# Feed-forward up phase and token-wise norm: the first two activations are deferred into the later pair steps, and the norm steps are rescheduled

A Trainium2 kernel in Tile, reviewed for correctness before it was run.

## The reference

~~~python
import math
import jax, jax.numpy as jnp
from jax import lax
import numpy as np
D_MODEL = 1024
BATCH = 1
SEQ = 1024
DEPTH = 2
DEC_BATCH = 1
DEC_SEQ = 32
PAST_LEN = 128
CHUNK = 64
N_A = DEPTH // 2
N_B = DEPTH - N_A
D_MIX = D_MODEL
CONV_W = 3
N_HEADS = 16
HEAD_DIM = D_MODEL // N_HEADS
D_ATT = N_HEADS * HEAD_DIM
D_FF = 2816
Q_BLOCK = 128
EPS = 1e-6
kernel_name = "yoco_shortconv_fox_convffn_step"
def _rmsnorm(x, g):
    xf = x.astype(jnp.float32)
    y = xf * lax.rsqrt(jnp.mean(xf * xf, axis=-1, keepdims=True) + EPS)
    return (y * g.astype(jnp.float32)).astype(x.dtype)
def _causal_dwconv(x, ctx, w):
    T = x.shape[1]
    xp = jnp.concatenate([ctx.astype(x.dtype), x], axis=1)
    y = xp[:, 0:T] * w[0]
    for i in range(1, CONV_W):
        y = y + xp[:, i:i + T] * w[i]
    return y, xp[:, T:]
def _mixer_a(h, ctx, w_in, conv_w, w_out):
    gb, gc, u = jnp.split(h @ w_in, 3, axis=-1)
    z, new_ctx = _causal_dwconv(gc * u, ctx, conv_w)
    return (gb * z) @ w_out, new_ctx
def _conv_ffn(h, ctx, w_up, conv_w, w_down):
    up = h @ w_up
    upc, new_ctx = _causal_dwconv(up, ctx, conv_w)
    g, v = jnp.split(upc, 2, axis=-1)
    return (jax.nn.silu(g) * v) @ w_down, new_ctx
def _fox_attend(q, k, v, cq, ck, qpos, kpos):
    s = jnp.einsum('bqhd,bkhd->bhqk', q, k).astype(jnp.float32) * (HEAD_DIM ** -0.5)
    s = s + jnp.swapaxes(cq, 1, 2)[..., :, None] - jnp.swapaxes(ck, 1, 2)[..., None, :]
    mask = kpos[None, :] <= qpos[:, None]
    s = jnp.where(mask, s, -jnp.inf)
    p = jax.nn.softmax(s, axis=-1)
    return jnp.einsum('bhqk,bkhd->bqhd', p.astype(v.dtype), v)
def _fox_mix(q, k_all, v_all, logf_all):
    B, T = q.shape[0], q.shape[1]
    Tk = k_all.shape[1]
    c = jnp.cumsum(logf_all.astype(jnp.float32), axis=1)
    cq = c[:, Tk - T:]
    kpos = jnp.arange(Tk)
    qpos = jnp.arange(Tk - T, Tk)
    if T % Q_BLOCK == 0:
        nb = T // Q_BLOCK
        qb = jnp.moveaxis(q.reshape(B, nb, Q_BLOCK, N_HEADS, HEAD_DIM), 1, 0)
        cqb = jnp.moveaxis(cq.reshape(B, nb, Q_BLOCK, N_HEADS), 1, 0)
        pb = qpos.reshape(nb, Q_BLOCK)
        ob = lax.map(lambda a: _fox_attend(a[0], k_all, v_all, a[1], c, a[2], kpos), (qb, cqb, pb))
        return jnp.moveaxis(ob, 0, 1).reshape(q.shape)
    return _fox_attend(q, k_all, v_all, cq, c, qpos, kpos)
def _trunk(x, sa, sf, past_k, past_v, past_logf,
           a_norm, w_a_in, a_conv_w, w_a_out, kv_norm, w_kv, b_f, b_norm, w_q, w_o,
           ffn_norm, w_ffn_up, ffn_conv_w, w_ffn_down, final_norm):
    B, T, _ = x.shape
    new_sa, new_sf = [], []
    k_new = v_new = logf_new = None
    k_all = v_all = logf_all = None
    for l in range(DEPTH):
        if l < N_A:
            y, st = _mixer_a(_rmsnorm(x, a_norm[l]), sa[l], w_a_in[l], a_conv_w[l], w_a_out[l])
            new_sa.append(st)
        else:
            j = l - N_A
            if j == 0:
                kvf = _rmsnorm(x, kv_norm) @ w_kv
                k_new = kvf[..., :D_ATT].reshape(B, T, N_HEADS, HEAD_DIM)
                v_new = kvf[..., D_ATT:2 * D_ATT].reshape(B, T, N_HEADS, HEAD_DIM)
                logf_new = jax.nn.log_sigmoid(kvf[..., 2 * D_ATT:].astype(jnp.float32)
                                              + b_f.astype(jnp.float32))
                if past_k is None:
                    k_all, v_all, logf_all = k_new, v_new, logf_new
                else:
                    k_all = jnp.concatenate([past_k.astype(k_new.dtype), k_new], axis=1)
                    v_all = jnp.concatenate([past_v.astype(v_new.dtype), v_new], axis=1)
                    logf_all = jnp.concatenate([past_logf.astype(jnp.float32), logf_new], axis=1)
            q = (_rmsnorm(x, b_norm[j]) @ w_q[j]).reshape(B, T, N_HEADS, HEAD_DIM)
            o = _fox_mix(q, k_all, v_all, logf_all)
            y = o.reshape(B, T, D_ATT) @ w_o[j]
        x = x + y
        f, st = _conv_ffn(_rmsnorm(x, ffn_norm[l]), sf[l], w_ffn_up[l], ffn_conv_w[l], w_ffn_down[l])
        new_sf.append(st)
        x = x + f
    return (_rmsnorm(x, final_norm), jnp.stack(new_sa), jnp.stack(new_sf),
            k_new, v_new, logf_new.astype(x.dtype))
def setup_inputs(seed: int = 0) -> dict:
    key = jax.random.key(seed)
    ks = jax.random.split(key, 24)
    f32 = jnp.float32
    nrm = lambda k, shape, s: jax.random.normal(k, shape, f32) * s
    gain = lambda k, shape: 1.0 + 0.01 * jax.random.normal(k, shape, f32)
    w_kv = nrm(ks[9], (D_MODEL, 2 * D_ATT + N_HEADS), D_MODEL ** -0.5)
    w_kv = w_kv.at[:, 2 * D_ATT:].multiply(0.1)
    return {
        "x_prompt": nrm(ks[0], (BATCH, SEQ, D_MODEL), 1.0),
        "x_sample": nrm(ks[1], (DEC_BATCH, DEC_SEQ, D_MODEL), 1.0),
        "state_conv_a": nrm(ks[2], (N_A, DEC_BATCH, CONV_W - 1, D_MIX), 1.0),
        "state_ffn_conv": nrm(ks[3], (DEPTH, DEC_BATCH, CONV_W - 1, 2 * D_FF), 1.0),
        "cache_k": nrm(ks[4], (DEC_BATCH, PAST_LEN, N_HEADS, HEAD_DIM), 1.0),
        "cache_v": nrm(ks[5], (DEC_BATCH, PAST_LEN, N_HEADS, HEAD_DIM), 1.0),
        "cache_logf": jax.nn.log_sigmoid(4.0 + 0.1 * jax.random.normal(ks[6], (DEC_BATCH, PAST_LEN, N_HEADS), f32)),
        "a_norm": gain(ks[7], (N_A, D_MODEL)),
        "w_a_in": nrm(ks[8], (N_A, D_MODEL, 3 * D_MIX), D_MODEL ** -0.5),
        "a_conv_w": nrm(ks[10], (N_A, CONV_W, D_MIX), CONV_W ** -0.5),
        "w_a_out": nrm(ks[11], (N_A, D_MIX, D_MODEL), D_MIX ** -0.5),
        "kv_norm": gain(ks[12], (D_MODEL,)),
        "w_kv": w_kv,
        "b_f": 4.0 + 0.1 * jax.random.normal(ks[13], (N_HEADS,), f32),
        "b_norm": gain(ks[14], (N_B, D_MODEL)),
        "w_q": nrm(ks[15], (N_B, D_MODEL, D_ATT), D_MODEL ** -0.5),
        "w_o": nrm(ks[16], (N_B, D_ATT, D_MODEL), D_ATT ** -0.5),
        "ffn_norm": gain(ks[17], (DEPTH, D_MODEL)),
        "w_ffn_up": nrm(ks[18], (DEPTH, D_MODEL, 2 * D_FF), D_MODEL ** -0.5),
        "ffn_conv_w": nrm(ks[19], (DEPTH, CONV_W, 2 * D_FF), CONV_W ** -0.5),
        "w_ffn_down": nrm(ks[20], (DEPTH, D_FF, D_MODEL), D_FF ** -0.5),
        "final_norm": gain(ks[21], (D_MODEL,)),
    }
def reference(x_prompt, x_sample, state_conv_a, state_ffn_conv, cache_k, cache_v, cache_logf,
              a_norm, w_a_in, a_conv_w, w_a_out, kv_norm, w_kv, b_f, b_norm, w_q, w_o,
              ffn_norm, w_ffn_up, ffn_conv_w, w_ffn_down, final_norm):
    weights = (a_norm, w_a_in, a_conv_w, w_a_out, kv_norm, w_kv, b_f, b_norm, w_q, w_o,
               ffn_norm, w_ffn_up, ffn_conv_w, w_ffn_down, final_norm)
    Bp = x_prompt.shape[0]
    sa0 = jnp.zeros((N_A, Bp, CONV_W - 1, D_MIX), x_prompt.dtype)
    sf0 = jnp.zeros((DEPTH, Bp, CONV_W - 1, 2 * D_FF), x_prompt.dtype)
    y_prompt, p_conv_a, p_ffn_conv, p_k, p_v, p_logf = _trunk(
        x_prompt, sa0, sf0, None, None, None, *weights)
    y_sample, s_conv_a, s_ffn_conv, s_k, s_v, s_logf = _trunk(
        x_sample, state_conv_a, state_ffn_conv, cache_k, cache_v, cache_logf, *weights)
    return (y_prompt, y_sample, p_conv_a, p_ffn_conv, p_k, p_v, p_logf,
            s_conv_a, s_ffn_conv, s_k, s_v, s_logf)
_drawn_inputs = setup_inputs
def setup_inputs(seed=0):
    import zlib
    import numpy as np
    out = dict(_drawn_inputs(seed))
    spreads = {}
    factors = {'cache_logf': 200.0,
     'a_norm': 3.829,
     'kv_norm': 157.76,
     'b_norm': 200.0,
     'ffn_norm': 26.765,
     'final_norm': 163.425,
     'cache_k': 29.063,
     'cache_v': 37.474}
    for name, (base, spread) in spreads.items():
        noise = np.random.default_rng([zlib.crc32(name.encode()), seed]).standard_normal(out[name].shape)
        drawn = base * np.exp(spread * noise) if base else spread * noise
        out[name] = __import__('jax').numpy.asarray(drawn.astype(out[name].dtype))
    for name, factor in factors.items():
        out[name] = (out[name] * factor).astype(out[name].dtype)
    return out
~~~

## The kernel before

This version passed the check below.

Parts that the change does not touch are left out, as marked.

~~~python
from contextlib import ExitStack, contextmanager
from itertools import zip_longest
import numpy as np
import concourse.bass as bass
import concourse.bacc as bacc
import concourse.tile as tile
from concourse import mybir
from concourse.bass_utils import run_bass_kernel_spmd
from concourse.masks import make_identity
F32 = mybir.dt.float32
BF = mybir.dt.bfloat16
F32R = mybir.dt.float32r
AF = mybir.ActivationFunctionType
OP = mybir.AluOpType
D = 1024
SEQ = 1024
DEC = 32
PAST = 128
HEADS = 16
HD = 64
DFF = 2816
EPS = 1e-6
TT = SEQ + DEC
S0 = SEQ
PAD = 2
TC = TT + PAD
CA = ((0, 384), (384, 768), (768, TT))
LO, HI = slice(0, 64), slice(64, 128)
HALF = ((LO, HI), (HI, LO))
CH = ((0, 352), (352, 704), (704, TT))
HALVES = ((0, TT // 2), (TT // 2, TT))
HB = TT // 2
QB = HB // 2
SIDE = TT // 12
WID = TT + 2 * PAD
ENDS = tuple((i, i + TT // 4) for i in range(0, TT, TT // 4))
NK = D // 128
NF = DFF // 128
NP = HEADS // 2
SLOTS = 20
UPSLOTS = 14
NEG = -3.0e38
ORDER = (0, 2, 1, 3)
BANKS = dict(d=(3, 512), s=(2, 1024), o=(1, 512))
UPBANKS = dict(d=(2, 512), p=(3, 1024))
WIDE = ''.join(t * n for t, (n, _) in BANKS.items())
AHEAD = 30
MATMULS = 6
# ... lines 49 to 53 left out
class InOrder:
    def __init__(self, tc, engine):
        self.tc, self.engine = tc, engine
    def __getattr__(self, name):
        f = getattr(self.engine, name)
        return lambda *a, **k: self.tc.keep_in_program_order(f(*a, **k))
class Strict:
    def __init__(self, tc, nc):
# ... lines 62 to 65 left out
class Net:
    def __init__(self, ctx, tc, a):
        self.tc, self.nc, self.a = tc, tc.nc, a
        self.xp = ctx.enter_context(tc.tile_pool(name="xp", bufs=3 * NK))
        self.wp = ctx.enter_context(tc.tile_pool(name="wp", bufs=4))
        self.cp = ctx.enter_context(tc.tile_pool(name="cp", bufs=1))
        self.sm = ctx.enter_context(tc.tile_pool(name="sm", bufs=2))
        self.dr = ctx.enter_context(tc.tile_pool(name="dr", bufs=1, space=bass.MemoryType.DRAM))
        self.wide = True
        self.turn = 0
        self.xd = [[self.dr.tile([128, HB], F32, name=f"xd{m}{i}") for i in range(2)] for m in range(NK)]
        self.last = []
        self.ready = []
        self.jobs, self.due, self.step = [], {}, 0
    @contextmanager
    def strict(self):
        nc, self.nc = self.nc, Strict(self.tc, self.nc)
        yield
        self.nc = nc
    def at(self, steps, fn):
        self.due.setdefault(self.step + steps, []).append(fn)
    def job(self, fn, cost=0.5, wait=0, label=None):
        self.jobs.append((self.step + wait, cost, fn, label))
    def until(self, label):
        while label and any(j[3] == label for j in self.jobs):
            self.jobs.pop(0)[2]()
    def tick(self, room=1.0):
        self.step += 1
        for fn in self.due.pop(self.step, ()):
            fn()
        while self.jobs and room > 0 and self.jobs[0][0] <= self.step:
            _, cost, fn, _ = self.jobs.pop(0)
            fn()
            room -= cost
    def finish(self):
        while self.due:
# ... lines 102 to 105 left out
    def keep(self, name, shape=None, dt=F32):
        return self.xp.tile(shape or [128, TT], dt, name=name, tag="x")
    def slot(self, name, shape=None, dt=F32, tag="slot", bufs=None):
        return self.ph.tile(shape or [128, TT], dt, name=name, tag=tag, **({"bufs": bufs} if bufs else {}))
# ... lines 110 to 112 left out
    def phase(self, bufs, temps=("slot", None), banks=BANKS):
        self.temps, self.banks, self.rtag = temps, banks, ("slot", None) if temps[0] == "slot" else ("rs", 1)
        with (self.tc.tile_pool(name="ph", bufs=bufs) as self.ph,
              self.tc.tile_pool(name="ps", bufs=1, space=bass.MemoryType.PSUM) as self.ps):
# ... lines 117 to 126 left out
    def bank(self, tag):
        n, w = self.banks[tag]
        return self.ps.tile([128, w], F32, name="pb_" + tag, tag=tag, bufs=n)
    def dbank(self):
        if not self.wide or self.banks is UPBANKS:
            return self.bank("d")
        tag = WIDE[self.turn % len(WIDE)]
# ... lines 134 to 144 left out
    def const(self, name, src, shape):
        t = self.cp.tile(shape, F32, name=name)
        self.nc.sync.dma_start(t, src)
        return t
    def consts(self):
        nc, a = self.nc, self.a
        self.gain = self.const("gain", a["gains"], [128, 6, NK])
        self.kq = self.cp.tile([128, 2, NK], F32, name="kq")
        nc.vector.tensor_copy(self.kq[:, 0], self.gain[:, 2])
        nc.vector.tensor_scalar(self.kq[:, 1], self.gain[:, 3], HD ** -0.5, None, op0=OP.mult)
        self.ident = self.cp.tile([128, 128], F32, name="ident")
        make_identity(nc, self.ident)
        self.ones = self.cp.tile([128, 128], F32, name="ones")
        nc.vector.memset(self.ones, 1.0)
        self.epst = self.cp.tile([128, 1], F32, name="epst")
        nc.vector.memset(self.epst, EPS)
    def staged(self, src, raw=None):
        nc = self.nc
        raw = raw or self.wp.tile([128, NK, 128], F32, name="wraw", bufs=1)
        nc.sync.dma_start(raw, src.rearrange("p (k c) -> p k c", c=128))
        h, l = (self.wp.tile([128, NK, 128], F32R, name=n, tag="w") for n in ("wh", "wl"))
        self.ready.append((h, l))
        yield
        self.nc.scalar.activation(h, raw, AF.Copy)
# ... lines 169 to 171 left out
    def weights(self, src, gain=None, keep=False, cuts=((0, 8),)):
        nc = self.nc
        raw = self.wp.tile([128, NK, 128], F32, name="wraw", bufs=1)
        src = src.rearrange("p (k c) -> p k c", c=128)
        for i, j in cuts:
            nc.sync.dma_start(raw[:, i:j], src[:, i:j])
        if gain is not None:
            n = 128 // len(gain)
            for i, g in enumerate(gain):
                cs = slice(i * n, (i + 1) * n)
                nc.gpsimd.tensor_mul(raw[:, :, cs], raw[:, :, cs], g[:, :, None].to_broadcast([128, NK, n]))
        h, l = (self.keep(n, [128, NK, 128], F32R) if keep else self.wp.tile([128, NK, 128], F32R, name=n, tag="w")
# ... lines 184 to 188 left out
    def split(self, src, name, gain=None, keep=True, cuts=((slice(0, TT), slice(0, TT)),)):
        nc = self.nc
        h, l = ((self.keep if keep else self.slot)(name + i, dt=F32R) for i in "hl")
        for d, p in cuts:
            if gain is None:
                self.high = nc.scalar.activation(h[:, d], src[:, p], AF.Copy)
                nc.vector.tensor_sub(l[:, d], src[:, p], h[:, d].bitcast(F32))
# ... lines 196 to 216 left out
    def unit(self, src, xs, dst, before=0):
# ... lines 218 to 220 left out
        if self.fresh:
            for t, c in zip(self.outer(w, xs, CH), CH):
                for p, d in spread(c, before):
                    nc.scalar.activation(dst[:, d], t[:, p.start - c[0]:p.stop - c[0]], AF.Copy)
            self.raws.append((dst, before))
            self.fresh -= 1
            if not self.fresh:
# ... lines 228 to 239 left out
    def square_add(self, x, acc, m, hurry=False):
        nc = self.nc
        n = x.shape[-1]
        if m == 0:
            nc.scalar.activation(acc, x, AF.Square)
            return lambda: None
        sq = self.temp("sq")[:, :n]
        nc.scalar.activation(sq, x, AF.Square)
        return lambda: (nc.vector if hurry or m == NK - 1 else nc.gpsimd).tensor_add(acc, acc, sq)
    def rstd(self, acc, cuts=CH):
        out = self.rs = self.slot("rstd", None, F32, *self.rtag)
# ... lines 251 to 254 left out
    def rstd_steps(self, acc, out, c, own=False):
# ... lines 256 to 263 left out
        e, w, r = (self.sm.tile([SIDE, n], F32, name="n" + k, tag="n" + k, bufs=2) for k in "ewr")
# ... lines 265 to 281 left out
    def tokenwise(self, weight, acts, x, scale, units=(), lag=False):
        g, hurry = len(acts), not units
        banks, wide = self.singles(self.spare()), self.singles()
        acc, out = self.keep("acc"), self.keep("rstd")
        def add(ps, m, c, cs):
            self.nc.vector.tensor_add(x[m][:, cs], x[m][:, cs], ps)
            self.at(1, self.square_add(x[m][:, cs], acc[:, cs], m, hurry))
            if not hurry:
                i = c[0] // HB
                self.nc.sync.dma_start(self.xd[m][i][:, c[0] - i * HB:c[1] - i * HB], x[m][:, cs])
        self.b = {n: [None] * (NK // 2) for n in ("11", "12", "21", "22", "t1", "t2", "t3", "t4")}
        for c in ENDS:
            cs, n = slice(*c), c[1] - c[0]
            early = [next(wide)[:, :n] for _ in range(NK)] if lag and c is ENDS[0] else []
            for m, ps in enumerate(early):
                self.chain(ps, weight(m), acts, c, range(g - 1))
            if c is ENDS[-1]:
                for i, u in enumerate(units):
                    w = self.staged(u, self.keep("wr", [128, NK, 128]) if i else None)
                    next(w)
                    for k in range(2):
                        self.at(3 + 3 * i + k, lambda w=w: next(w))
                for m in range(2 if units else 0):
                    for k, f in enumerate(self.part(x, 0, m)):
                        self.at(NK - 2 + m + k, f)
            for m in range(NK):
                ps = early[m] if early else next(banks)[:, :n]
                self.chain(ps, weight(m), acts, c, range(g - 1, g) if early else None)
                self.tick()
                self.at(1, lambda ps=ps, m=m, c=c, cs=cs: add(ps, m, c, cs))
            steps = self.rstd_steps(acc, out, c, True)
            for k in range(3):
                self.at((2 if c is ENDS[-1] else 3) + k, lambda f=steps: next(f))
            if c is ENDS[-1]:
                self.norm = scale(c, out[:, cs])
            else:
                for f in scale(c, out[:, cs]):
                    self.job(f, 0.45, 9 if c is ENDS[-2] and units else 7)
        for fn in self.due.pop(self.step + 1):
            fn()
        if hurry:
            self.finish()
            for f in self.norm:
                f()
    def part(self, x, i, m):
        n = "21"[m < NK // 2] + "12"[i]
        def high():
            src = x[m][:, slice(*HALVES[i])]
            t = self.b[n][m % (NK // 2)] = (self.slot if n == "12" else self.keep)("b", [128, 2, HB], F32R)
            self.nc.scalar.activation(t[:, 0], src, AF.Copy)
        def low():
            t = self.b[n][m % (NK // 2)]
            self.nc.vector.tensor_sub(t[:, 1], x[m][:, slice(*HALVES[i])], t[:, 0].bitcast(F32))
        return high, low
    def normalise(self, x, gain):
        def one(m, c, r):
            xc = x[m][:, slice(*c)]
            self.nc.vector.scalar_tensor_tensor(xc, xc, self.gain[:, gain, m:m + 1], r, op0=OP.mult, op1=OP.mult)
        def f(c, r):
            return [lambda m=m: one(m, c, r) for m in range(NK)]
        return f
    def result(self, x):
        per = 2
        def some(m, c, r):
            nc, cs, n = self.nc, slice(*c), c[1] - c[0]
            y = self.keep("y", [128, per, n])
            for i in range(per):
                gain = self.gain[:, 5, m + i:m + i + 1]
                if c is ENDS[-1] and m + per < NK:
                    nc.vector.scalar_tensor_tensor(y[:, i], x[m + i][:, cs], gain, r, op0=OP.mult, op1=OP.mult)
                else:
# ... lines 353 to 355 left out
        def f(c, r):
            return [lambda m=m: some(m, c, r) for m in range(0, NK, per)]
        return f
    def resident(self, units):
        ws = [self.weights(u, keep=i > 1) for i, u in enumerate(units)]
        return lambda m: [tuple(t[:, m % 2 * 4 + k] for t in ws[m // 2]) for k in range(4)]
    def halo(self, u, st):
        v = bass.AP(tensor=u.tensor, offset=u.offset, ap=[u.ap[0], [SEQ + PAD, 2], [1, PAD]])
# ... lines 364 to 367 left out
    def conv(self, u, w):
        y = self.tap(u, w)
        self.taps(y, u, w, 1)
        self.taps(y, u, w, 2)
        return y
    def tap(self, u, w):
        y = self.slot("y", [128, TC])
        self.nc.scalar.activation(y, u[:, 0:TC], AF.Copy, scale=w[:, 0:1])
        return y
    def taps(self, y, u, w, i):
        self.nc.vector.scalar_tensor_tensor(y, u[:, i:i + TC], w[:, i:i + 1], y, op0=OP.mult, op1=OP.add)
    def down(self, units, acts, x, done=None, lag=False):
        for _ in self.down_steps(units, acts, x, done, lag):
            pass
    def down_steps(self, units, acts, x, done=None, lag=False):
        nc, g = self.nc, len(acts)
        tiles, early = {}, {}
        banks = self.singles() if lag else iter(self.dbank, None)
        def wt(i):
            if i // 8 not in tiles:
                tiles[i // 8] = self.weights(units[i // 8])
            h, l = tiles[i // 8]
            return h[:, i % 8], l[:, i % 8]
        def some(m, c, ks=None):
            ps = early.setdefault((m, c), None)
            if ps is None:
                ps = early[m, c] = next(banks)[:, :c[1] - c[0]]
            self.chain(ps, [wt(m * g + k) for k in range(g)], acts, c, ks)
            return ps
        for m in range(2 if lag else 0):
            for c in CH:
                some(m, c, range(g - 1))
        for m in range(NK):
            for c in CH:
                ps = some(m, c, range(g - 1, g) if (m, c) in early else None)
                nc.vector.tensor_add(x[m][:, c[0]:c[1]], x[m][:, c[0]:c[1]], ps)
                if done:
                    done(m, c)
                yield
    def normed(self, x, name, gain, first=False):
        acc = (self.slot if first else self.keep)("acc")
        parts = {}
        def f(m, c=(0, TT)):
            if self.late_square(x[m], acc, m, c):
                return
            parts[m] = self.split(x[m], name, None if gain is None else self.gain[:, gain, m:m + 1],
                                  cuts=[(slice(*c),) * 2 for c in (CH if first and m == 0 else ((0, TT),))])
            if c[0] == 0 or m < NK - 1:
                with self.tc.issue_after(self.high.ins):
                    self.square_add(x[m], acc, m)()
        return f, acc, parts
    def late_square(self, x, acc, m, c):
        if m == NK - 1 and c != (0, TT):
            self.square_add(x[:, c[0]:c[1]], acc[:, c[0]:c[1]], m)()
        return c[1] < TT
    def begin(self, x, early, late):
        k2, b = NK // 2, self.b
        us = [self.slot("u", [128, WID]) for _ in range(2)]
        one, two = (slice(*c) for c in HALVES)
        orders = tuple(range(NK)), tuple(k + i for k in range(k2) for i in (0, k2))
        def made(n, k, src):
            def high():
                near = n in ("t2", "t4") or n == "t3" and k < 2
                t = b[n][k] = (self.keep if near else self.slot)("b", [128, 2, HB], F32R)
                self.nc.scalar.activation(t[:, 0], src, AF.Copy)
            def low():
                t = b[n][k]
                self.nc.vector.tensor_sub(t[:, 1], src, t[:, 0].bitcast(F32))
            return high, low
        def first(k):
            p, q = x[k], x[k + k2]
            self.nc.vector.tensor_sub(p[:, one], p[:, two], p[:, one])
            self.nc.vector.tensor_sub(p[:, two], q[:, two], p[:, two])
        def second(k):
            q = x[k + k2]
            self.nc.vector.tensor_sub(q[:, two], q[:, two], x[k][:, one])
            self.nc.vector.tensor_sub(q[:, one], q[:, two], q[:, one])
        for i in range(2):
            c = HALVES[i]
            ps = [self.bank("p").rearrange("p (q c) -> p q c", q=2) for _ in us]
            for n, m in enumerate(orders[i]):
                if i == 0:
                    for j in range(n + 2 if n == 0 else n + 3, min(n + 4, NK)):
                        for k, f in enumerate(self.part(x, 0, j)):
                            self.at(1 + k, f)
                    if n >= 5:
                        self.norms(x, orders[1][2 * n - 10:2 * n - 8])
# ... lines 455 to 457 left out
                for p, (h, l) in zip(ps, self.ready):
                    w = (h[:, m], l[:, m])
                    for q in range(2):
                        cq = slice(q * QB, (q + 1) * QB)
                        for z, (f, g) in enumerate(((0, 0), (0, 1), (1, 0))):
                            self.nc.tensor.matmul(p[:, q, :QB], w[f], t[:, g, cq], start=(n == 0 and z == 0),
                                                  stop=(n == NK - 1 and z == 2), skip_group_check=True)
                if i and n == 4 or not i and n == 0:
                    next(early)
                self.tick(0.4)
            for u, p in zip(us, ps):
                if i == 0:
                    self.nc.scalar.activation(u[:, PAD:PAD + HB].rearrange("p (q c) -> p q c", q=2), p[:, :, :QB],
                                              AF.Copy)
                else:
                    for d, q, s in self.cuts():
                        self.nc.scalar.activation(u[:, d], p[:, q, s], AF.Copy)
        self.ready = []
        sums = [(n, k, x[k + d][:, h]) for n, ks, d, h in (
            ("t1", range(k2), 0, one), ("t3", (2, 3), 0, two), ("t2", range(k2), k2, two), ("t3", (0, 1), 0, two),
            ("t4", range(k2), k2, one)) for k in ks]
        for k in range(k2):
            self.job(lambda k=k: first(k), 1.4)
        for k in range(k2):
            self.job(lambda k=k: second(k), 1.4)
        todo = [made(*t) for t in sums]
        for (high, _), (_, low) in zip(todo + [(None, None)], [(None, None)] + todo):
            if high:
                self.job(high, 0)
            if low:
                self.job(low, 0.7)
        for cost, f in late(us):
            self.job(f, cost)
        return b, us
    def norms(self, x, ms):
        for m in ms:
            self.at(1, self.norm[m])
        for j, m in enumerate(ms):
            for k, f in enumerate(self.part(x, 1, m)):
                self.at(1 + j + k, f)
    def cuts(self):
        a, n = HB + PAD, SEQ - HB - QB
        return ((slice(a, a + QB), 0, slice(0, QB)), (slice(a + QB, a + QB + n), 1, slice(0, n)),
                (slice(WID - DEC, WID), 1, slice(n, QB)))
    def pipeline(self, n, group, make, down, done):
        acts, pend = [], None
        first = n % group
        groups = [list(range(first))] if first else []
        groups += [list(range(i, i + group)) for i in range(first, n, group)]
        for gi, g in enumerate(groups):
            mine = []
            for j, i in enumerate(g):
                mine.append(make(i))
                if j == 0 and pend and not (gi == len(groups) - 1):
                    down(*pend, None)
                    pend = None
            if pend:
                down(*pend, None)
            pend = (gi, mine)
        down(*pend, done)
    def convs(self, state, taps, n):
        t = self.slot("cv", [128, 11, n], F32, "cv", 1)
        st, cw, out = (t[:, i:j].rearrange("p i n -> p (i n)").rearrange("p (n i) -> p n i", n=n)
                       for i, j in ((0, 4), (4, 7), (7, 11)))
        self.nc.sync.dma_start(st, state)
        self.nc.sync.dma_start(cw, taps)
        return st, cw, out
    def mixer(self, x, parts, after):
        a, nc = self.a, self.nc
        xs = [parts[k] for k in range(NK)]
        st, cw, out = self.convs(a["st_a"], a["cw_a"], NK)
        def make(t):
            gc = self.slot("gc")
# ... lines 531 to 536 left out
            self.tail(out[:, t], u)
            y = self.conv(u, cw[:, t])
            gb = self.slot("gb")
            self.unit(a["w_in"][t], xs, gb)
            for p, d in spread((0, TT), PAD, PAD):
                nc.vector.tensor_mul(y[:, d], y[:, d], gb[:, p])
            return self.split(y, "act", keep=False, cuts=spread((0, TT), PAD, PAD))
        def down(gi, acts, after):
            units = a["w_out"][4 * gi:4 * gi + 4]
            if after:
                ws = self.resident(units)
                with self.strict():
                    self.tokenwise(ws, acts, x, after, self.first(0))
            else:
                self.down(units, acts, x)
        self.pipeline(NK, 4, make, down, after)
        nc.sync.dma_start(a["o_conv_a"], out)
# ... lines 554 to 557 left out
    def operand(self, src, keep=False):
        nc, shape = self.nc, [128, 2, NK // 2, 128]
        t = self.keep("wk", shape, F32R) if keep else self.wp.tile(shape, F32R, name="wb", tag="w")
        nc.scalar.activation(t[:, 0], src, AF.Copy)
        nc.vector.tensor_sub(t[:, 1], src, t[:, 0].bitcast(F32))
        return t
    def product(self, ps, w, b, begin=True, end=True):
        nc = self.nc
        for q in range(2):
            cs = slice(q * QB, (q + 1) * QB)
            for k, t in enumerate(b):
                for n, (i, j) in enumerate(((0, 0), (0, 1), (1, 0))):
                    nc.tensor.matmul(ps[:, q, :QB], w[:, i, k], t[:, j, cs], start=(begin and k == 0 and n == 0),
                                     stop=(end and k == len(b) - 1 and n == 2), skip_group_check=True)
    def pair(self, top, low, b, us, near=False):
        u = (self.keep if near else self.slot)("u", [128, WID])
        v = self.slot("u", [128, WID])
        us += [u, v]
        mid = self.slot("mid", [128, HB], F32, "mid", 2)
        a11, a12, a21, a22 = self.block(top, 0), self.block(top, 1), self.block(low, 0), self.block(low, 1)
        s1, s2, s3 = (self.slot("ws", [128, NK // 2, 128], F32, "ws", 3) for _ in range(3))
        banks, ops = {}, {}
# ... lines 580 to 582 left out
        def operand(i, src, *sums):
# ... lines 584 to 588 left out
            return add, split
        def product(i, bank, n, begin=True):
            def f():
                if begin:
                    banks[bank] = two(self.bank("p"))
                self.product(banks[bank], ops[i], b[n], begin=begin)
            return f
        def got(bank):
            return banks[bank][:, :, :QB]
        return (
            (*operand(0, a11), product(0, "p", "11"), lambda: self.nc.scalar.activation(m, got("p"), AF.Copy)),
            (*operand(1, s2, ("add", s1, a21, a22), ("sub", s2, s1, a11)), product(1, "q", "t2"),
             lambda: self.nc.vector.tensor_add(m, m, got("q"))),
            (*operand(2, a12), product(2, "p", "21", False), lambda: self.nc.scalar.activation(c11, got("p"), AF.Copy)),
            (*operand(3, s3, ("sub", s3, a11, a21)), product(3, "q", "t3"),
             lambda: self.nc.vector.tensor_add(u3, m, got("q"))),
            (*operand(4, s1), product(4, "r", "t1"), lambda: self.late(v, u3, got("r"))),
            (*operand(5, a22), product(5, "q", "t4"), lambda: self.nc.vector.tensor_sub(u3, u3, got("q"))),
            (*operand(6, s2, ("sub", s2, a12, s2)), product(6, "r", "22", False), lambda: self.late(u, m, got("r"))),
        )
    def plain(self, top, low, b, us):
        us += [self.slot("u", [128, WID]) for _ in range(2)]
        raw = [[self.block(src, i) for i in range(2)] for src in (top, low)]
        yield
        w = [[self.operand(t, True) for t in raw[0]]]
        yield
        for j, u in enumerate(us):
            for i in (1, 0):
                ps = self.bank("p").rearrange("p (q c) -> p q c", q=2)
                for k in range(2):
                    self.product(ps, w[j][k], b["12"[k] + "12"[i]], begin=k == 0, end=k == 1)
                    self.tick(2.1)
                    if len(w) < 2:
                        w.append([self.operand(t) for t in raw[1]])
                for d, q, s in self.cuts() if i else ((slice(PAD, PAD + QB), 0, slice(0, QB)),
                                                      (slice(PAD + QB, PAD + HB), 1, slice(0, QB))):
                    self.nc.scalar.activation(u[:, d], ps[:, q, s], AF.Copy)
                yield
    def late(self, dst, src, ps):
        for d, q, s in self.cuts():
            self.nc.vector.tensor_add(dst[:, d], src[:, q, s], ps[:, q, s])
    def first(self, l):
        return [self.a["w_up"][l, i] for i in (0, NF)]
    def ffn(self, l, x, done):
        a, nc = self.a, self.nc
        later = []
        st, cw, out = self.convs(a["st_f"][l], a["cw_f"][l], 2 * NF)
        def act(t, g, v):
            y = {}
            def taps(i, u, t):
                self.halo(u, st[:, t])
                self.tail(out[:, t], u)
                y[i] = self.tap(u, cw[:, t])
            def last():
                self.nc.vector.tensor_mul(y[1], y[1], y[0])
                h = (self.slot if t % 2 else self.keep)("acth", dt=F32R)
                low = self.slot("actl", dt=F32R)
                for d, p in spread((0, TT), PAD, PAD):
                    self.nc.scalar.activation(h[:, d], y[1][:, p], AF.Copy)
                    self.nc.vector.tensor_sub(low[:, d], y[1][:, p], h[:, d].bitcast(F32))
                acts.append((h, low))
            todo = ((1.0, lambda: taps(0, g, t)),
                    (1.3, lambda: self.taps(y[0], g, cw[:, t], 1)),
                    (1.3, lambda: self.taps(y[0], g, cw[:, t], 2)),
                    (0.3, lambda: self.nc.scalar.activation(y[0], y[0], AF.Silu)),
                    (1.0, lambda: taps(1, v, NF + t)),
                    (1.3, lambda: self.taps(y[1], v, cw[:, NF + t], 1)),
                    (1.3, lambda: self.taps(y[1], v, cw[:, NF + t], 2)),
                    (2.5, last))
            return todo
        acts = []
        for t in range(1, NF):
            if t == 1:
                with self.strict():
                    early = self.plain(a["w_up"][l, 1], a["w_up"][l, NF + 1], self.b, later)
                    b, us = self.begin(x, early, lambda us: act(0, *us))
                    for _ in early:
                        pass
                self.finish()
                for _, f in act(1, *later):
                    f()
                fill, n, at, many, lag = iter(()), 0, 0, 4 * NK, 10
                continue
            if t % 2 == 0 and t < NF - 2:
                for _ in fill:
                    pass
                fill, acts, n, at = self.stream(a["w_down"][l, t - 2:t], acts), [], many, -lag
            us = []
            for todo in self.pair(a["w_up"][l, t], a["w_up"][l, NF + t], b, us, t == 2):
                for f in todo:
                    f()
                at += 1
                while n and (many - n) * (14 - lag) < at * many:
                    n -= 1
                    next(fill, None)
            for _, f in act(t, *us):
                f()
            if t % 2:
                lag = 2
        for m in range(NK):
            self.load(x, m)
        units = a["w_down"][l, NF - 4:]
        if done:
            self.down(units, acts, x, done, True)
        else:
            ws = [self.operand(self.block(u, i), n % 2) for n, u in enumerate(units) for i in range(2)]
            with self.strict():
                self.tokenwise(lambda m: [(ws[m][:, 0, k], ws[m][:, 1, k]) for k in range(4)], acts, x,
                               self.result(x), lag=True)
        nc.sync.dma_start(a["o_conv_f"][l], out)
    def stream(self, units, acts):
        nc = self.nc
        for m in range(NK):
            if m % 2 == 0:
                w = self.operand(self.block(units[m // 4], m // 2 % 2))
            ws = [(w[:, 0, m % 2 * 2 + k], w[:, 1, m % 2 * 2 + k]) for k in range(2)]
            for i, d in enumerate(self.xd[m]):
                t = self.slot("xs", [128, HB], F32, "xs", 3)
                for q in range(2):
                    c = ENDS[2 * i + q]
                    ps = self.bank("d")[:, :QB]
                    self.chain(ps, ws, acts, c)
                    nc.scalar.activation(t[:, q * QB:(q + 1) * QB], ps, AF.Copy)
                    if q:
# ... lines 713 to 721 left out
    def forget(self, xs):
# ... lines 723 to 738 left out
        z = self.keep("z", [H, TT])
        low = self.keep("zl", [H, TT])
        for t in CH:
            n = t[1] - t[0]
            ps = self.bank("s")
            for k, (xh, xl) in enumerate(xs):
                nc.tensor.matmul(ps[:48, :n], w[:, k], xh[:, t[0]:t[1]], start=(k == 0), stop=False)
                nc.tensor.matmul(ps[:48, :n], w[:, k], xl[:, t[0]:t[1]], start=False, stop=(k == NK - 1))
            nc.scalar.activation(low[:, t[0]:t[1]], ps[32:32 + H, :n], AF.Copy)
            nc.vector.tensor_add(z[:, t[0]:t[1]], ps[:H, :n], low[:, t[0]:t[1]])
            nc.vector.tensor_mul(z[:, t[0]:t[1]], z[:, t[0]:t[1]], self.rs[:H, t[0]:t[1]])
        yield
# ... lines 751 to 801 left out
        for src, dst, old in ((ek, self.kb, self.cb), (eq, self.qb, None)):
            t = self.keep("er", [4 * H, TT])
            for b0 in range(0, NK + 1, 4):
                ps = self.bank("s")
                n = min(512, TT - b0 * 128)
                for b in range(b0, min(NK + 1, b0 + 4)):
                    m = min(128, TT - b * 128)
                    nc.tensor.transpose(ps[:4 * H, (b - b0) * 128:(b - b0) * 128 + m],
                                        src[:m, b].rearrange("p h r -> p (h r)"), self.ident[:m, :m])
                if b0 + 4 > NK and old is not None:
                    nc.tensor.transpose(ps[:4 * H, 128:256], src[:, NK + 1].rearrange("p h r -> p (h r)"), self.ident)
                    told = self.keep("er2", [4 * H, PAST])
# ... lines 814 to 817 left out
    def scratch(self):
        self.kb, self.qb, self.cb, self.oh, self.ol = (
            self.dr.tile(shape, F32, name=n) for n, shape in (
                ("kbd", [HEADS, 4, TT]), ("qbd", [HEADS, 4, TT]), ("cbd", [HEADS, 4, PAST]),
                ("ohd", [NP, 128, TT]), ("old", [NP, 128, TT])))
    def put(self, dst, src, low=None):
        nc = self.nc
        hi = dst.rearrange("p b (x c) -> p b x c", c=64)[:, :, 0:4:3]
        lo = dst.rearrange("p b (x c) -> p b x c", c=64)[:, :, 1:3]
        v = src.rearrange("p b (x c) -> p b x c", c=64)
        nc.scalar.activation(hi, v, AF.Copy)
        (low or nc.vector).tensor_sub(lo, v, hi.bitcast(F32))
    def stacks(self, h):
        def new(name):
            return self.slot(name, None, F32R, "stk", 4) if h % 3 == 2 else self.keep(name, dt=F32R)
        return {"h": h, **{n: new(n) for n in ("ka", "kb", "qa", "qb")}}
    def fill(self, s, t, c):
        nc, cs, h = self.nc, slice(*c), s["h"]
        self.last.append(nc.sync.dma_start(self.a["o_k"][h // 2][HALF[h % 2][0], cs], t[LO]))
        nc.scalar.activation(s["ka"][LO, cs], t[LO], AF.Copy)
        nc.scalar.activation(s["qa"][HI, cs], t[HI], AF.Copy)
        low = nc.gpsimd if h else nc.vector
        low.tensor_sub(s["ka"][HI, cs], t[LO], s["ka"][LO, cs].bitcast(F32))
        low.tensor_sub(s["qa"][LO, cs], t[HI], s["qa"][HI, cs].bitcast(F32))
        if h == 0:
            nc.scalar.activation(s["kb"][LO, cs], t[LO], AF.Copy)
# ... lines 844 to 878 left out
    def soften(self, blocks, rows):
        nc = self.nc
        nb = len(blocks)
        st = self.sm.tile([128, 6], F32, name="st", bufs=6)
        for i, (ps, m, prob) in enumerate(blocks):
            w, end = ps.shape[-1], SEQ - 128 + m
            nc.vector.tensor_tensor_reduce(prob, ps, self.mask[:rows, end - w:end], -1.0, -NEG, OP.add, OP.min,
                                           st[:rows, i:i + 1])
        for i, (ps, m, prob) in enumerate(blocks):
            nc.scalar.activation(prob, prob, AF.Exp, bias=st[:rows, i:i + 1], scale=-1.0,
                                 accum_out=st[:rows, 2 + i:3 + i])
        nc.vector.reciprocal(st[:rows, 4:4 + nb], st[:rows, 2:2 + nb])
        for i, (ps, m, prob) in enumerate(blocks):
            nc.vector.tensor_scalar(prob, prob, st[:rows, 4 + i:5 + i], None, op0=OP.mult)
    def scores(self, s, j):
        nc = self.nc
        blocks = []
        for b in (2 * j, 2 * j + 1):
# ... lines 897 to 903 left out
            if j > 1 or b == 2 * j:
                slot, at = self.slot("prob", [128, SEQ], F32, "prob", 4), 0
            blocks.append((ps[:, :n], 128, slot[:, at:at + n]))
            at += n
        self.soften(blocks, 128)
        return [b[2] for b in blocks]
    def mix(self, s, j, probs, direct=None):
# ... lines 911 to 919 left out
        def av(b, pt, n):
            for h in range(2):
                for kt in (2 * b, 2 * b + 1):
                    off = (kt - 2 * b) * 256
                    m = min(256, n - off)
                    nc.tensor.matmul(ob[:, 256 - m:], vt[:, kt], pt[:, h * 512 + off:h * 512 + off + m],
                                     start=(kt == 0 and h == 0), stop=(kt == 2 * j + 1 and h == 1),
                                     skip_group_check=True)
        for b in range(j + 1):
# ... lines 929 to 1203 left out
OUTS = {
# ... lines 1205 to 1207 left out
def kernel(**inputs):
# ... lines 1209 to 1211 left out
    for n, v in ins.items():
        arrays[f"in_{n}"] = v
        args[n] = nc.dram_tensor(f"in_{n}", v.shape, mybir.dt.from_np(v.dtype), kind="ExternalInput").ap()
    for n, shape in OUTS.items():
        args[n] = nc.dram_tensor(f"out_{n}", shape, F32, kind="ExternalOutput").ap()
# ... lines 1217 to 1237 left out
~~~

## The change

The change moves the convolution and SiLU work of feed-forward tiles 0 and 1 out of the `t == 1` opening. It is queued in `put_off` and interleaved with the weight-pair steps of `t == 2` and `t == 3`, so the tensor engine can start the pairs sooner. The down-projection stream of the first group starts later (`lag` 12) so that its activations are ready. In `tokenwise` the norm steps get one uniform delay for every token range, shorter than before for all but the last, and the scaling jobs of the first three ranges get one uniform, shorter delay.

~~~diff
--- before.py
+++ after.py
@@ -310,14 +310,14 @@
                 self.tick()
                 self.at(1, lambda ps=ps, m=m, c=c, cs=cs: add(ps, m, c, cs))
             steps = self.rstd_steps(acc, out, c, True)
             for k in range(3):
-                self.at((2 if c is ENDS[-1] else 3) + k, lambda f=steps: next(f))
+                self.at(2 + k, lambda f=steps: next(f))
             if c is ENDS[-1]:
                 self.norm = scale(c, out[:, cs])
             else:
                 for f in scale(c, out[:, cs]):
-                    self.job(f, 0.45, 9 if c is ENDS[-2] and units else 7)
+                    self.job(f, 0.45, 6)
         for fn in self.due.pop(self.step + 1):
             fn()
         if hurry:
             self.finish()
@@ -419,9 +419,9 @@
     def late_square(self, x, acc, m, c):
         if m == NK - 1 and c != (0, TT):
             self.square_add(x[:, c[0]:c[1]], acc[:, c[0]:c[1]], m)()
         return c[1] < TT
-    def begin(self, x, early, late):
+    def begin(self, x, early):
         k2, b = NK // 2, self.b
         us = [self.slot("u", [128, WID]) for _ in range(2)]
         one, two = (slice(*c) for c in HALVES)
         orders = tuple(range(NK)), tuple(k + i for k in range(k2) for i in (0, k2))
@@ -485,11 +485,10 @@
             if high:
                 self.job(high, 0)
             if low:
                 self.job(low, 0.7)
-        for cost, f in late(us):
-            self.job(f, cost)
-        return b, us
+        self.pending = us
+        return b
     def norms(self, x, ms):
         for m in ms:
             self.at(1, self.norm[m])
         for j, m in enumerate(ms):
@@ -633,9 +632,9 @@
         a, nc = self.a, self.nc
         later = []
         st, cw, out = self.convs(a["st_f"][l], a["cw_f"][l], 2 * NF)
         def act(t, g, v):
-            y = {}
+            y, into = {}, acts
             def taps(i, u, t):
                 self.halo(u, st[:, t])
                 self.tail(out[:, t], u)
                 y[i] = self.tap(u, cw[:, t])
@@ -645,45 +644,42 @@
                 low = self.slot("actl", dt=F32R)
                 for d, p in spread((0, TT), PAD, PAD):
                     self.nc.scalar.activation(h[:, d], y[1][:, p], AF.Copy)
                     self.nc.vector.tensor_sub(low[:, d], y[1][:, p], h[:, d].bitcast(F32))
-                acts.append((h, low))
-            todo = ((1.0, lambda: taps(0, g, t)),
-                    (1.3, lambda: self.taps(y[0], g, cw[:, t], 1)),
-                    (1.3, lambda: self.taps(y[0], g, cw[:, t], 2)),
-                    (0.3, lambda: self.nc.scalar.activation(y[0], y[0], AF.Silu)),
-                    (1.0, lambda: taps(1, v, NF + t)),
-                    (1.3, lambda: self.taps(y[1], v, cw[:, NF + t], 1)),
-                    (1.3, lambda: self.taps(y[1], v, cw[:, NF + t], 2)),
-                    (2.5, last))
-            return todo
+                into.append((h, low))
+            return [lambda: taps(0, g, t), lambda: self.taps(y[0], g, cw[:, t], 1), lambda: self.taps(y[0], g, cw[:, t], 2),
+                    lambda: self.nc.scalar.activation(y[0], y[0], AF.Silu), lambda: taps(1, v, NF + t),
+                    lambda: self.taps(y[1], v, cw[:, NF + t], 1), lambda: self.taps(y[1], v, cw[:, NF + t], 2), last]
         acts = []
         for t in range(1, NF):
             if t == 1:
                 with self.strict():
                     early = self.plain(a["w_up"][l, 1], a["w_up"][l, NF + 1], self.b, later)
-                    b, us = self.begin(x, early, lambda us: act(0, *us))
+                    b = self.begin(x, early)
                     for _ in early:
                         pass
                 self.finish()
-                for _, f in act(1, *later):
-                    f()
-                fill, n, at, many, lag = iter(()), 0, 0, 4 * NK, 10
+                put_off = [f for i, us in enumerate((self.pending, later)) for f in act(i, *us)]
+                fill, n, at, many, lag = iter(()), 0, 0, 4 * NK, 12
                 continue
             if t % 2 == 0 and t < NF - 2:
                 for _ in fill:
                     pass
                 fill, acts, n, at = self.stream(a["w_down"][l, t - 2:t], acts), [], many, -lag
             us = []
             for todo in self.pair(a["w_up"][l, t], a["w_up"][l, NF + t], b, us, t == 2):
-                for f in todo:
+                for f in todo + tuple(put_off[:t - 1]):
                     f()
+                put_off = put_off[t - 1:]
                 at += 1
                 while n and (many - n) * (14 - lag) < at * many:
                     n -= 1
                     next(fill, None)
-            for _, f in act(t, *us):
-                f()
+            put_off += act(t, *us)
+            if t > 2:
+                for f in put_off:
+                    f()
+                put_off = []
             if t % 2:
                 lag = 2
         for m in range(NK):
             self.load(x, m)
~~~

## The check

The check is the build for the chip, then a run in the instruction-level simulator with its race detector on. The run must end, and the outputs must be finite and agree with the reference within bounds. The ways it can end:

A. it passes
B. a data race: two accesses to the same memory (SBUF, PSUM or DRAM) that nothing orders, a PSUM bank conflict among them
C. a semaphore race: a wait that different increments can meet, or an increment or clear that is not ordered with a wait and can change what the wait sees
D. deadlock or hang: instructions wait on each other for ever, whether the build finds the cycle, the simulator stops, or the run times out
E. NaN or inf turns up in an output or on the way
F. wrong values: finite, but they differ from the reference by more than the check allows
G. a read of memory that was never written or still holds another tile's data, or an access out of bounds
H. the build refuses the kernel: no space, an operand or instruction that the hardware rules do not allow, or a check of the builder such as low-precision accumulation
I. the chip stops the program with an error

## The review, before the run

**Deferred activations.** `put_off` starts with 16 functions: 8 for tile 0 and 8 for tile 1.
- `pair` returns 7 steps. At `t == 2`, `put_off[:t - 1]` takes one per step, leaving `last` of tile 0 and all of tile 1. Tile 2's 8 are then appended.
- At `t == 3` two run per step. Tile 0's `last` runs in step 1 and tile 1's `last` in step 5.
- `at` starts at -12 and is -5 after `t == 2`. It reaches 1 in step 6 of `t == 3`, the first step where `(many - n) * 2 < at * 32` holds.
- The first `next(fill)` therefore sees both entries. Steps 6 and 7 issue 16 yields each.
- `into` is bound when `act` is called. Tiles 0 and 1 fill the list already handed to `stream`; tiles 2 and 3 fill the new one. Safe.

**Slots, in code order, taking `UPSLOTS` = 14.** `b["12"]` is last used in `plain`, so 6 `b` tiles stay in the slot tag (four `t1`, two `t3`).
- Entering `t == 2`: 6 + 4 `u` tiles = 10. The peak there is 12.
- At `t == 3` step 5: 6 `b`, `v` of tile 2, tile 0's `actl`, one `y`, two new `u`, `acth`, `actl` = 13.
- At step 7, with the second `y` of tile 2, it is 14, before the stream's last yields free three.
- Tag "x": 22 `b` tiles + near `u` + `acth` of tile 0 = 24 = `3 * NK`. Tile 2's `acth` is written only after the stream ends.
- It is tight, but program order always fits, so there is no slot deadlock. PSUM use is unchanged.

**Scaling jobs.** With `rstd_steps` at s+2 to s+4, jobs at s+6 follow the write of `out`. Range 1 is fully scaled (3 + 3 + 2 jobs) before `part(x, 0, m)` reads it at s+6 of the last range. Range 2 is now scaled earlier than `norms` needs. Safe.

**Start of the norm steps: least trusted.** Let s be the step after the tick for `m == 7` of a range.
- `self.at(1, ... add(...))` puts `add` for `m == 7` in `due[s+1]`.
- Then `self.at(2 + k, lambda f=steps: next(f))` puts the first norm step in `due[s+2]`, at once.
- At tick s+1, `add` runs. Its `self.at(1, self.square_add(...))` computes the square immediately but appends the `tensor_add` into `acc` to `due[s+2]`, behind the norm step.
- `tick` runs that list in insertion order. The norm's read of `acc` is emitted before the eighth square is added.

The old delay of 3 for ranges 0 to 2 put the norm step at s+3, after the add. The last range could use 2 because `for fn in self.due.pop(self.step + 1)` runs `add` without advancing `self.step`. Its accumulator add then falls at s+1. The old condition encoded exactly this difference, and the new line drops it.

The body of `rstd_steps` is not shown. It takes `acc` and runs in three `next` calls, and a first segment that does not read `acc` is unlikely. If that segment reads it, the mean square for tokens 0 to 791 lacks 128 of 1024 features. The rstd is then about sqrt(8/7), or 7%, too large.

Tile orders the late add after the read as a write-after-read. So there is no race, `acc` is already initialised by `m == 0`, and all values stay finite. The error enters the first feed-forward input and also the final output through `result`. It is far beyond fp32 split error.

**Other.** `self.pending` is set before use, the tuple concatenation is well typed, and no semaphore is hand-written.

Chances: A 13%, B 2%, C 1%, D 6%, E 1%, F 74%, G 1%, H 2%, I 0%.

Forecast: F

## The result

The version gave wrong values.

~~~text
output 0 (1, 1024, 1024): relative error 1.212e-01 (under 2e-2 is asked for); farthest at (0, 552, 796): -154.4537353515625 for -0.7754595279693604
output 1 (1, 32, 1024): relative error 1.019e-04 (under 2e-2 is asked for); farthest at (0, 19, 803): -115.44925689697266 for -115.75936126708984
output 2 (1, 1, 2, 1024): relative error 8.364e-07 (under 2e-2 is asked for); farthest at (0, 0, 0, 289): -36.02039337158203 for -36.020484924316406
output 3 (2, 1, 2, 5632): relative error 4.693e-02 (under 2e-2 is asked for); farthest at (1, 0, 1, 3185): 19.755006790161133 for 29.45928955078125
output 4 (1, 1024, 16, 64): relative error 1.488e-02 (under 2e-2 is asked for); farthest at (0, 793, 1, 32): 13.460455894470215 for -14.05456256866455
output 5 (1, 1024, 16, 64): relative error 1.488e-02 (under 2e-2 is asked for); farthest at (0, 792, 1, 11): 7.4607319831848145 for -15.695552825927734
output 6 (1, 1024, 16): relative error 1.605e-02 (under 2e-2 is asked for); farthest at (0, 792, 12): -19.003559112548828 for -20.26849937438965
output 7 (1, 1, 2, 1024): relative error 6.113e-07 (under 2e-2 is asked for); farthest at (0, 0, 1, 458): 26.668285369873047 for 26.66835594177246
output 8 (2, 1, 2, 5632): relative error 1.354e-06 (under 2e-2 is asked for); farthest at (1, 0, 0, 640): -33.100711822509766 for -33.10089111328125
output 9 (1, 32, 16, 64): relative error 1.611e-06 (under 2e-2 is asked for); farthest at (0, 7, 9, 38): 344.98052978515625 for 344.98162841796875
output 10 (1, 32, 16, 64): relative error 1.597e-06 (under 2e-2 is asked for); farthest at (0, 10, 11, 26): 282.18719482421875 for 282.1882629394531
output 11 (1, 32, 16): relative error 1.942e-06 (under 2e-2 is asked for); farthest at (0, 22, 14): -32.591163635253906 for -32.59107971191406
~~~

## The repair

A later version passed the same check. Against the failing version:

~~~diff
--- before.py
+++ after.py
@@ -305,19 +305,19 @@
                     for k, f in enumerate(self.part(x, 0, m)):
                         self.at(NK - 2 + m + k, f)
             for m in range(NK):
                 ps = early[m] if early else next(banks)[:, :n]
                 self.chain(ps, weight(m), acts, c, range(g - 1, g) if early else None)
                 self.tick()
                 self.at(1, lambda ps=ps, m=m, c=c, cs=cs: add(ps, m, c, cs))
             steps = self.rstd_steps(acc, out, c, True)
             for k in range(3):
-                self.at(2 + k, lambda f=steps: next(f))
+                self.at(1, lambda k=k, f=steps: self.at(1 + k, lambda: next(f)))
             if c is ENDS[-1]:
                 self.norm = scale(c, out[:, cs])
             else:
                 for f in scale(c, out[:, cs]):
                     self.job(f, 0.45, 6)
         for fn in self.due.pop(self.step + 1):
             fn()
         if hurry:
             self.finish()
~~~

## Why

**The fault.** In `tokenwise`, the line `self.at(2 + k, lambda f=steps: next(f))` starts the norm of a token range before the eighth square has been added to `acc`. Let s be the value of `self.step` after the tick for `m == 7` of one of the first three ranges.

1. At s, `self.at(1, lambda ps=ps, m=m, c=c, cs=cs: add(ps, m, c, cs))` goes into `due[s+1]`.
2. Still at s, the changed line puts the first norm step into `due[s+2]`.
3. At tick s+1, `add` runs. `self.at(1, self.square_add(...))` computes the square and appends its addition to `due[s+2]`, behind the norm step.
4. At tick s+2 the list runs in insertion order. The norm step comes first, the addition second.

The addition for `m == 6` runs at s+1, so only the last 128 of 1024 features are missing. The rstd comes out too large, by about sqrt(8/7), or 7%, if the features share the energy evenly.

The last range escapes. After the loop, `for fn in self.due.pop(self.step + 1)` runs `add` without advancing `self.step`, so its addition falls in `due[s+1]`, before the norm at s+2. The old expression `(2 if c is ENDS[-1] else 3) + k` encoded this one-step difference.

**How the message follows.** `ENDS` cuts 1056 tokens into four ranges of 264, so the late addition leaves tokens 0 to 791 wrongly scaled and 792 to 1055 rightly scaled. The sample tokens, 1024 to 1055, lie in the right range, and outputs 1 and 8 to 11 agree. Outputs 2 and 7 come before the norm and agree.

In outputs 4, 5 and 6 the farthest points are at tokens 793, 792 and 792. These are exactly the tokens whose three-tap window mixes wrongly and rightly scaled tokens. A common scale on a whole token is largely removed by the next RMS norm, while a mixture is not. That reading fits the positions but was not measured separately. These three outputs stayed within the bound.

Outputs 0 and 3 exceeded it. Output 3 is farthest in layer 1, whose input attends to the wrong prompt tokens. The layer 0 state comes from tokens 1022 and 1023, in the right range. The large miss at token 552 of output 0 is no 7% rescaling. A changed attention weight could produce it, but nothing shown proves that.

**The repair.** Its only line is `self.at(1, lambda k=k, f=steps: self.at(1 + k, lambda: next(f)))`. The registration is itself deferred into `due[s+1]`, behind `add`. When it runs, the addition is already in `due[s+2]`, and the norm step is appended after it. The first three ranges still start at s+2, now in the right order.

For the last range the registrations run inside the same `pop` loop. Addition and norm step then both land in `due[s+1]`, in that order, one step earlier than before. The order now follows from list insertion in both cases. This is a cure: the read of `acc` is emitted after its last write.

**What has nothing to do with it.** The repair leaves `self.job(f, 0.45, 6)`, `put_off`, `self.pending`, `into` and `lag` 12 as they were, and that version passed.

**Not settled.** The body of `rstd_steps` is left out, so its read of `acc` in the first segment is inferred from the failure and the repair. The share of the error due to the final norm against the feed-forward norms is not separated.

## On a chip

A chip can be expected to give wrong values of the same kind, because the instructions are emitted in the wrong order and Tile's semaphores faithfully keep that order: the late addition waits for the norm's read of `acc`. This rests on the code; no chip run is shown.

## The review in hindsight

The review was right in cause and letter. The deciding step was to follow `due` by index through two nested deferrals. It saw that `add` at s+1 "computes the square immediately but appends the `tensor_add` into `acc` to `due[s+2]`, behind the norm step", and that `tick` runs the list in insertion order. It also explained why the last range could use 2, which turned the dropped condition into evidence.

The predicted extent, tokens 0 to 791, is borne out by the sample outputs and by the boundary at 792. The review correctly expected finite values and no race, and correctly cleared the scaling jobs and the slots, which the repair leaves unchanged.

One small gap: it did not follow the 7% through the next RMS norm. That norm probably cancels most of a whole-token scale, which would explain why outputs 4 to 6 stayed inside the bound and the miss showed mainly in outputs 0 and 3.

## What to carry to other kernels

When work is deferred by a step count and a deferred function defers more work, count the steps through every level and then the insertion order within one step. A special case on the last trip, such as a `pop` that does not advance the counter, may be the reason for an uneven delay, so unify the delays only after counting both cases. Where a consumer must follow a producer, check that it is queued behind the producer's own entry, as the repair arranges, and that its delay is no shorter, instead of relying on a matched number. A framework that orders accesses as emitted will keep a wrong emission order without complaint, so a run may show it first in the values.
